# A change to a kernel

A Trainium2 kernel in raw Bass. Each change is traced through the code before it is run; then its result is given, and at the end why.

## The inputs

From the reference program:

~~~python
D_MODEL = 2048
BATCH = 1
SEQ = 256
DEPTH = 1
ATT_HEAD_DIM = 128
ATT_HEADS_PER_GROUP = 8
DILATION_GROUPS = ((128, 1), (512, 4), (2048, 16))
N_ATT_GROUPS = len(DILATION_GROUPS)
ATT_GROUP_WIDTH = ATT_HEADS_PER_GROUP * ATT_HEAD_DIM
ROPE_DIM = ATT_HEAD_DIM // 4
ROPE_THETA = 500000.0
ATT_BLOCK = 128
RET_HEADS = 8
RET_QK_DIM = D_MODEL // 16
RET_V_DIM = 2 * RET_QK_DIM
RET_CHUNK = 128
RET_ROT_BASE = 10000.0
N_EXPERT_GROUPS = 4
EXPERTS_PER_GROUP = 8
N_EXPERTS = N_EXPERT_GROUPS * EXPERTS_PER_GROUP
TOP_K = 2
EXPERT_HIDDEN = D_MODEL // 4
MOE_BLOCK = 128
ALPHA = (2.0 * DEPTH) ** 0.25
BETA = (8.0 * DEPTH) ** -0.25
LN_EPS = 1e-5
NEG_INF = -1e30
IN_SPLITS = (N_ATT_GROUPS * ATT_GROUP_WIDTH,) * 3 + (RET_HEADS * RET_QK_DIM,) * 2 + (RET_HEADS * RET_V_DIM,) * 2 + (D_MODEL,) * 2
IN_WIDTH = sum(IN_SPLITS)
kernel_name = "hybrid_dilated_attn_retention_hmoe_deepnorm"
_drawn_inputs = setup_inputs
def setup_inputs(seed: int = 0) -> dict:
    key = jax.random.key(seed)
    ks = jax.random.split(key, 17)
    f32 = jnp.float32
    L, D = DEPTH, D_MODEL
    nrm = lambda k, shape, scale: jax.random.normal(k, shape, f32) * scale
    return {
        "x": nrm(ks[0], (BATCH, SEQ, D), 1.0),
        "positions": jnp.broadcast_to(jnp.arange(SEQ, dtype=jnp.int32), (BATCH, SEQ)),
        "w_in": nrm(ks[1], (L, D, IN_WIDTH), D ** -0.5),
        "w_branch_attn": nrm(ks[2], (L, ATT_GROUP_WIDTH, D), ATT_GROUP_WIDTH ** -0.5),
        "w_branch_ret": nrm(ks[3], (L, RET_HEADS * RET_V_DIM, D), (RET_HEADS * RET_V_DIM) ** -0.5),
        "w_out": nrm(ks[4], (L, D, D), BETA * D ** -0.5),
        "ln1_scale": 1.0 + nrm(ks[5], (L, D), 0.02),
        "ln1_bias": nrm(ks[6], (L, D), 0.02),
        "w_group_router": nrm(ks[7], (L, D, N_EXPERT_GROUPS), D ** -0.5),
        "b_group_router": nrm(ks[8], (L, N_EXPERT_GROUPS), 0.01),
        "w_expert_router": nrm(ks[9], (L, N_EXPERT_GROUPS, D, EXPERTS_PER_GROUP), D ** -0.5),
        "b_expert_router": nrm(ks[10], (L, N_EXPERT_GROUPS, EXPERTS_PER_GROUP), 0.01),
        "w_expert_gate": nrm(ks[11], (L, N_EXPERTS, D, EXPERT_HIDDEN), D ** -0.5),
        "w_expert_up": nrm(ks[12], (L, N_EXPERTS, D, EXPERT_HIDDEN), D ** -0.5),
        "w_expert_down": nrm(ks[13], (L, N_EXPERTS, EXPERT_HIDDEN, D), BETA * EXPERT_HIDDEN ** -0.5),
        "ln2_scale": 1.0 + nrm(ks[14], (L, D), 0.02),
        "ln2_bias": nrm(ks[15], (L, D), 0.02),
    }
def setup_inputs(seed=0):
    import zlib
    import numpy as np
    out = dict(_drawn_inputs(seed))
    spreads = {}
    factors = {'b_group_router': 18.636, 'b_expert_router': 8.0, 'ln2_scale': 7.768, 'ln2_bias': 7.664}
    for name, (base, spread) in spreads.items():
        noise = np.random.default_rng([zlib.crc32(name.encode()), seed]).standard_normal(out[name].shape)
        drawn = base * np.exp(spread * noise) if base else spread * noise
        out[name] = __import__('jax').numpy.asarray(drawn.astype(out[name].dtype))
    for name, factor in factors.items():
        out[name] = (out[name] * factor).astype(out[name].dtype)
    return out
~~~

## The kernel

This version passes the check below. Parts that the changes do not touch are left out, as marked.

~~~python
import math
from contextlib import ExitStack
import numpy as np
import concourse.bass as bass
from concourse import mybir
F32 = mybir.dt.float32
F32R = mybir.dt.float32r
I32 = mybir.dt.int32
ALU = mybir.AluOpType
ACT = mybir.ActivationFunctionType
AX_X = mybir.AxisListType.X
P = 128
SEQ = 256
TOK = SEQ // P
D = 2048
KD = D // P
CH = 512
# ... lines 18 to 27 left out
NE, NGRP, EPG = 32, 4, 8
HID = 512
KH = HID // P
ROWS = 64
ASSIGN = SEQ * 2
MORE = ASSIGN // ROWS
ALPHA = 2.0 ** 0.25
# ... lines 35 to 54 left out
TPC = KD // KT
# ... lines 56 to 65 left out
READ = {c: TPC * c + TPC - 1 + LAG for c in range(NC)}
# ... lines 67 to 89 left out
KQ = 8
# ... lines 91 to 93 left out
QS = KD // KQ
X_BANKS = 6
X_AFTER = ((0,), (1,), (2, 3), (4, 5), (6, 7))
ANGLES_AT, TRIG_AT, TABLES_AT = (4, 5, 6), 7, 8
EARLY = {14: 2, 30: 0}
ROUTER_AT = (3, 4, 5, 6, 7, 8, 9)
WR_LOADS = 1 + NGRP + 2 * 2 + 2
Z_TURN = {10: 0, 18: 1, 26: 2}
# ... lines 102 to 108 stand in the diff
C_INV = C_ID + P
NI = ROT_A + ROT_R
C_FIRST = C_INV + NI
C_TRI = C_FIRST
C_QS = C_TRI + P
C_KS = C_QS + 2 * TOK * HH
C_MASK = C_KS + 2 * TOK * HH
C_END = C_MASK + KEYS
R_IOTA = 0
R_U = R_IOTA + ASSIGN
R_ONE = R_U + P
R_E = R_ONE + P
R_P = R_E + NE
R_ROW = R_P + 1
R_ID = R_ROW + 1
R_END = R_ID + P
def constants():
# ... lines 126 to 150 left out
    route[:, R_IOTA:R_IOTA + ASSIGN] = np.arange(ASSIGN)
# ... lines 152 to 155 left out
    route[:, R_ROW] = t % ROWS
    route[:, R_ID:R_ID + P] = np.eye(P)
    return first, route
def build(nc, x, positions, w_in, w_branch_attn, w_branch_ret, w_out, ln1_scale, ln1_bias,
# ... lines 160 to 168 left out
    XH = at("XH", 0, [KD, SEQ], F32R)
    XL = at("XL", 16, [KD, SEQ], F32R)
# ... lines 171 to 190 left out
    ON = at("ON", 203.2, [TOK, DH])
# ... lines 192 to 198 left out
    RS = at("RS", 206.85, [TOK])
    EPS = at("EPS", 207.75, [TOK])
    BST = at("BST", 206.9, [TOK, 6])
    MV = at("MV", 206.95, [TOK, 2])
# ... lines 203 to 216 left out
    MT = at("MT", 164, [KD, SEQ])
    MH = at("MH", 0, [KD, SEQ], F32R)
    ML = at("ML", 16, [KD, SEQ], F32R)
    Z = at("Z", 180, [TOK, D])
# ... lines 221 to 224 left out
    ZHL = at("ZHL", 4, [KD, 2, TOK, P], F32R)
    XT = at("XT", 0, [KD, ASSIGN + ROWS])
    RC = at("RC", 196, [R_END])
    WR = at("WR", 199.75, [KD, NGRP + NE])
    WST = at("WST", 188, [4, NGRP, 4 * EPG])
    WSG = at("WSG", 190, [4, 4 * NGRP])
    WRB = at("WRB", 190.25, [KD, NGRP + NE])
    LSN = at("LSN", 192.55, [2, KD])
    RCC = at("RCC", 192.7, [2, NGRP + NE])
    LSB = at("LSB", 202.05, [2, KD])
    BR_B = at("BR_B", 202.2, [NGRP + NE])
    SEL = at("SEL", 60, [TOK, ASSIGN], F32R)
    SELF = at("SELF", 48, [TOK, ASSIGN])
# ... lines 238 to 240 left out
    RSTD1 = at("RSTD1", 202.7, [TOK])
    NHF = at("NHF", 202.75, [TOK])
    NMR = at("NMR", 202.82, [TOK])
# ... lines 244 to 272 left out
    START = small("START", [NE])
# ... lines 274 to 277 left out
    XPOS = small("XPOS", [2, TOK])
    YPOS = small("YPOS", [2, TOK])
    BLK = at("BLK", 54.25, [TOK, NE])
    VAL = small("VAL", [4])
    ITAB = small("ITAB", [2 * MORE + 1 + NE], I32)
    XE = at("XE", 36, [KD, ROWS])
# ... lines 284 to 286 left out
    HT = at("HT", 46, [KH, ROWS])
    YH = at("YH", 48, [2 * CH], F32R)
    YL = at("YL", 52, [2 * CH], F32R)
    S1B = at("S1B", 64, [D])
    B1B = at("B1B", 72, [D])
    S2B = at("S2B", 64, [D])
    B2B = at("B2B", 72, [D])
    DIAG = at("DIAG", 56, [2, 2 * TOK, P])
# ... lines 295 to 297 left out
    YPR = at("YPR", 176, [2 * SEQ])
    WTR = at("WTR", 178, [2 * SEQ])
# ... lines 300 to 303 left out
    PBASE = at("PBASE", 200.3, [1])
    WROW = at("WROW", 200.4, [1])
    PS = ctx.enter_context(nc.psum_tensor("PS", [P, 8, CH], F32))
# ... lines 307 to 309 left out
    def sem(name):
        return ctx.enter_context(nc.semaphore(name))
    raw_landed = [sem(f"raw_landed{i}") for i in range(RING)]
    hi_done, lo_done, tile_used = sem("hi_done"), sem("lo_done"), sem("tile_used")
    sums_read = sem("sums_read")
    x_landed = [sem(f"x_landed{q}") for q in range(4)]
    warm_ready = sem("warm_ready")
    pos_landed, c_landed, m_landed = sem("pos_landed"), sem("c_landed"), sem("m_landed")
    x_turned, x_high, x_low, red_done, trig_done = (sem("x_turned"), sem("x_high"), sem("x_low"),
                                                    sem("red_done"), sem("trig_done"))
    nat_ready, rotated, g_used = sem("nat_ready"), sem("rotated"), sem("g_used")
    turned, turn_read = sem("turned"), sem("turn_read")
    scored, masked, exped = sem("scored"), sem("masked"), sem("exped")
    p_turned, pt_act, pt_dve, o_done, o_norm = (sem("p_turned"), sem("pt_act"), sem("pt_dve"),
                                                sem("o_done"), sem("o_norm"))
    r_scored, r_masked, r_done, r_stats, r_rstd, r_norm, r_turned, r_read = (
        sem("r_scored"), sem("r_masked"), sem("r_done"), sem("r_stats"), sem("r_rstd"),
        sem("r_norm"), sem("r_turned"), sem("r_read"))
    b_high, b_low, m_ready, m_turned, m_read = (sem("b_high"), sem("b_low"), sem("m_ready"),
                                                sem("m_turned"), sem("m_read"))
    y_read, xc_landed, z_done = sem("y_read"), sem("xc_landed"), sem("z_done")
    m_high, m_low = sem("m_high"), sem("m_low")
    rc_landed, wr_landed, ln_stats, ln_rstd, nmr_ready = (
        sem("rc_landed"), sem("wr_landed"), sem("ln_stats"), sem("ln_rstd"), sem("nmr_ready"))
    router_ready, cc_sums, cc_read, z3_done, zt_turned, zt_read, lg_sums = (
# ... lines 335 to 348 stand in the diff
        sem("xe_ready"), sem("tanh_done"), sem("h_ready"),
        sem("h_turned"), sem("ht_ready"))
    y_act, y_dve, g_ready, spread, added = (sem("y_act"), sem("y_dve"), sem("g_ready"),
                                            sem("spread"), sem("added"))
    s1_landed, s2_landed, scaled, c_stats, c_rstd, rows_done, stored = (
        sem("s1_landed"), sem("s2_landed"), sem("scaled"), sem("c_stats"), sem("c_rstd"),
        sem("rows_done"), sem("stored"))
    x_rows = x.rearrange("b (t p) d -> p (b t) d", p=P)
    out_rows = out.rearrange("b (t p) d -> p (b t) d", p=P)
    w_in_k = w_in.rearrange("l (k p) n -> p (l k) n", p=P)
    w_a_k = w_branch_attn.rearrange("l (k p) n -> p (l k) n", p=P)
    w_r_k = w_branch_ret.rearrange("l (k p) n -> p (l k) n", p=P)
    w_o_k = w_out.rearrange("l (k p) n -> p (l k) n", p=P)
    gate_w = w_expert_gate.rearrange("l e (j p k) h -> p (l e) j (k h)", p=P, k=KQ)
# ... lines 363 to 369 stand in the diff
        eng.wait_ge(lo_done, tile + 1)
        eng.dma_start(RAW[:, i % RING], src).then_inc(raw_landed[i % RING], 16)
    def split_high(act, tile, i, turn):
        act.wait_ge(raw_landed[i % RING], (turn + i // RING) * 16 + 16)
        act.wait_ge(tile_used, tile + 1)
        act.activation(WH[:, i % RING], RAW[:, i % RING], ACT.Copy).then_inc(hi_done, 1)
    def split_low(dve, tile, i):
        dve.wait_ge(hi_done, tile + 1)
        dve.tensor_tensor(WL[:, i % RING], RAW[:, i % RING], WH[:, i % RING].bitcast(F32),
                          ALU.subtract).then_inc(lo_done, 1)
    def multiply_tile(pe, tile, i, high, low, k0, bank, first, last):
        pe.wait_ge(lo_done, tile + RING + 1)
        for j in range(KT):
            for t in range(TOK):
                hs, ls = (s[:, k0 + j, t * P:(t + 1) * P] for s in (high, low))
                wh, wl = WH[:, i % RING, j], WL[:, i % RING, j]
                end = last and j == KT - 1
                pe.matmul(PS[:, bank + t], hs, wh, start=first and j == 0, stop=False)
                pe.matmul(PS[:, bank + t], hs, wl, start=False, stop=False)
                mm = pe.matmul(PS[:, bank + t], ls, wh, start=False, stop=end)
# ... lines 390 to 393 left out
    def _(sp):
# ... lines 395 to 398 left out
        for half in range(2):
            for c, (_, _, col, step) in enumerate(CHUNKS):
# ... lines 401 to 431 left out
        def load_router(m):
# ... lines 433 to 437 left out
            elif m <= NGRP:
# ... lines 439 to 441 left out
            else:
# ... lines 443 to 446 left out
                sp.dma_start(LSB[:, m - NGRP - 1].rearrange("p (j k) -> p j k", k=KQ),
                             v.rearrange("l (j p k) -> p (l j) k", p=P, k=KQ),
# ... lines 449 to 464 left out
        for n in range(OUT):
            j, i = divmod(n, TPC)
            load_tile(sp, T3 + n, n, w_o_k[:, KT * i:KT * i + KT, j * CH:(j + 1) * CH])
            if n == 12:
                sp.wait_ge(m_low, KD)
# ... lines 470 to 473 left out
            if n == 11:
                sp.wait_ge(m_turned, 8)
                sp.dma_start(RC[:], route_consts).then_inc(rc_landed, 16)
            if n in LATE:
                if n == 10:
                    sp.wait_ge(y_read, 8)
                load_slot(0, 0, LATE[n])
        sp.wait_ge(tile_used, T4 + RING)
        sp.dma_start(S1B[:], ln1_scale.broadcast_to((P, D))).then_inc(s1_landed, 16)
        sp.dma_start(B1B[:], ln1_bias.broadcast_to((P, D))).then_inc(s1_landed, 16)
        load_gate_up(1, 1)
        with sp.Fori(0, NE - 2) as i:
# ... lines 486 to 492 stand in the diff
        n_more = sp.value_load(ITAB[0:1, 2 * MORE:2 * MORE + 1], min_val=0, max_val=MORE)
        with sp.If(n_more > 0):
            with sp.Fori(0, MORE) as i:
                with sp.If(i < n_more):
                    sp.wait_ge(d_used, (NE + 1) * (UNITS - GU))
                    expert = sp.value_load(ITAB[0:1, bass.ds(i, 1)], min_val=0, max_val=NE - 1)
                    load_gate_up(i + NE, expert)
                    load_down(i + NE, expert)
        for n in range(2 * TOK):
            sp.wait_ge(rows_done, n + 1)
            t, c0 = n // 2, (n % 2) * 2 * CH
            sp.dma_start(out_rows[:, t, c0:c0 + 2 * CH], Z[:, t, c0:c0 + 2 * CH]).then_inc(stored, 16)
        sp.wait_ge(stored, 16 * 2 * TOK)
    @block.tensor
    def _(pe):
# ... lines 508 to 510 left out
        def keep_busy(bank, count, ones, zeros):
            for _ in range(count):
                pe.matmul(PS[:, bank], ones, zeros, start=True, stop=True)
        pe.wait_ge(warm_ready, 1)
        keep_busy(0, 3, SM[:, 0:P], SM[:, P:P + CH])
# ... lines 516 to 545 left out
        def att_turn(half, h):
            pe.wait_ge(exped, half * HH + h + 1)
            for n in range(9):
                bank, col = (S0, n) if n < 3 else (S1 + (n - 3) // 4, (n - 3) % 4)
                mm = pe.transpose(PS[:, bank, col * P:(col + 1) * P], SM[:, n * P:(n + 1) * P], ident)
            mm.then_inc(p_turned, 1)
        def att_values(half, h):
# ... lines 553 to 555 left out
            for t in range(TOK):
                terms = [(g, k) for g in range(NG) for k in range(t + 1)]
                for n, (g, k) in enumerate(terms):
# ... lines 559 to 604 left out
        for half in range(2):
            for p in range(TILES):
# ... lines 607 to 629 left out
                for n, (q, kind, a, t) in enumerate(TURNS):
# ... lines 631 to 639 left out
        for n in range(BR):
            j, a, i = branch_tile(n)
            if i == 0:
                if j:
                    pe.wait_ge(y_read, 2 * (j - 1) + (1 if a else 2))
                elif a:
# ... lines 646 to 658 left out
        rid = RC[:, R_ID:R_ID + P]
        NR = NGRP + NE
        def turn_z(j, t):
            for b in range(4):
                mm = pe.transpose(PS[:, 6 + t, b * P:(b + 1) * P],
                                  Z[:, t, j * CH:(j + 1) * CH].rearrange("p (c b) -> p b c", b=4)[:, b], rid)
# ... lines 665 to 671 left out
        for n in range(OUT):
# ... lines 673 to 698 left out
            if n == CC_AT:
                pe.wait_ge(zt_read, TOK)
                pe.matmul(PS[:, 6, 0:2 * NR], RC[:, R_ONE:R_ONE + P], RCC[:].rearrange("p m n -> p (m n)"),
# ... lines 702 to 704 left out
        upper, ones = RC[:, R_U:R_U + P], RC[:, R_ONE:R_ONE + P]
# ... lines 706 to 709 left out
            pe.wait_ge(zt_read, 3 * TOK + t + 1)
            logits_of(3, t)
        keep_busy(2, FILL, rid, RC[:, R_IOTA:R_IOTA + CH])
        pe.wait_ge(assigned, 1)
        pe.matmul(PS[:, 1, PL:PL + 2 * NE], upper, AC[:].rearrange("p t e -> p (t e)"), start=True, stop=False)
        pe.matmul(PS[:, 1, PL + NE:PL + 2 * NE], ones, AC[:, 0], start=False, stop=False)
        pe.matmul(PS[:, 1, PL:PL + 2 * NE], ones, CUM[:].rearrange("p t e -> p (t e)"), start=False,
                  stop=True).then_inc(placed, 1)
# ... lines 718 to 746 stand in the diff
            mm.then_inc(xt_sums, 1)
        def gate_up(item, q, rows, more=False):
            for m in range(2):
                pe.wait_ge(w_landed[2 * q + m], item * 16 + (32 if more and q == 0 else 16))
            for j in range(KQ):
                k = KQ * q + j
                for m in range(2):
                    mm = pe.matmul(PS[m * ROWS:(m + 1) * ROWS, 0], rows[:, k, 0:ROWS],
                                   W[:, 2 * q + m, j * HID:(j + 1) * HID], start=k == 0, stop=k == KD - 1)
            mm.then_inc(gu_used, 2)
        def turn_hidden(item):
            for b in range(KH):
                mm = pe.transpose(PS[:, 1, b * ROWS:(b + 1) * ROWS],
                                  HB[0:ROWS].rearrange("p (c b) -> p b c", b=KH)[:, b],
                                  RC[0:ROWS, R_ID:R_ID + ROWS])
            mm.then_inc(h_turned, 1)
        def turn_hidden_more(item):
            pe.wait_ge(h_ready, item + 1)
            for b in range(KH):
                mm = pe.matmul(PS[:, 1, b * ROWS:(b + 1) * ROWS],
                               HB[0:ROWS].rearrange("p (c b) -> p b c", b=KH)[:, b],
                               RC[0:ROWS, R_ID:R_ID + ROWS], start=True, stop=True)
            mm.then_inc(h_turned, 1)
        def down(item, blocks, first=False, last=False, more=False):
            slot = 0 if last else GU
            for b in blocks:
# ... lines 773 to 776 left out
                if b % KB2 == 0:
                    pe.wait_ge(w_landed[slot + b // KB2], item * 16 + (32 if last else 0 if more else 16))
                for n in range(2):
                    for m in range(2):
                        col = (b % KB2) * D + (2 * m + n) * CH
                        mm = pe.matmul(PS[m * ROWS:(m + 1) * ROWS, 2 + n], HT[:, b],
# ... lines 783 to 786 left out
        def spread_rows(item, t):
            if t == 0:
                pe.wait_ge(g_ready, item + 1)
            for n in range(2):
                pe.wait_ge(added, item * 4 + (2 * t + n + 1))
                for part, y, ready in ((0, YH, y_act), (1, YL, y_dve)):
                    if t == 0:
                        pe.wait_ge(ready, item * 2 + (n + 1))
                    for m in range(2):
                        mm = pe.matmul(PS[:, 4 + 2 * n + m], GS[m * ROWS:(m + 1) * ROWS, t * P:(t + 1) * P],
# ... lines 797 to 828 stand in the diff
            pe.wait_ge(h_ready, i + 2)
            pe.wait_ge(xe_ready, i + 3)
            gate_up(i + 2, 0, XE)
            turn_hidden(i + 1)
            spread_rows(i, 0)
            gate_up(i + 2, 1, XE)
            spread_rows(i, 1)
            down(i + 1, range(KH))
        pe.wait_ge(h_ready, NE)
        turn_hidden(NE - 1)
        down(NE - 1, (0, 1), last=True)
        spread_rows(NE - 2, 0)
        down(NE - 1, (2,), last=True)
        spread_rows(NE - 2, 1)
        down(NE - 1, (3,), last=True)
        for t in range(TOK):
            spread_rows(NE - 1, t)
        n_more = pe.value_load(ITAB[0:1, 2 * MORE:2 * MORE + 1], min_val=0, max_val=MORE)
        with pe.If(n_more > 0):
            with pe.Fori(0, MORE) as i:
                with pe.If(i < n_more):
                    pe.wait_ge(xe_ready, i + (NE + 1))
                    for q in range(QS):
                        gate_up(i + NE, q, XE, more=True)
# ... lines 853 to 857 left out
    def _(act):
# ... lines 859 to 861 left out
        def high_x(b):
            act.wait_ge(x_turned, b + 1)
            act.activation(XH[:, 2 * b:2 * b + 2].rearrange("p k n -> p (k n)"), PS[:, 2 + b % X_BANKS],
                           ACT.Copy).then_inc(x_high, 1)
        def read_chunk(half, c):
# ... lines 867 to 869 left out
            if c in NATS:
# ... lines 871 to 873 left out
                elif before:
                    act.wait_ge(g_used, half * len(GRS) + GRS.index(before[-1]) + 1)
                if kind == "gr":
                    act.activation(TH[:], src, ACT.Tanh, scale=0.5)
                act.activation(NAT[:], src, ACT.Copy).then_inc(nat_ready, 1)
            elif kind == "va":
                act.activation(VA[:, g], src, ACT.Copy).then_inc(sums_read, 1)
            elif kind == "vr":
                act.activation(VR[:, g], src, ACT.Copy).then_inc(sums_read, 1)
            else:
                dst = GT[:, half:half + 1, g // 2, :, (g % 2) * CH:(g % 2 + 1) * CH]
                act.activation(dst.rearrange("p o t n -> p (o t) n"), src, ACT.Tanh,
                               scale=0.5).then_inc(sums_read, 1)
        def read_turn(half, n, kind, a, t):
# ... lines 888 to 896 left out
            act.activation(dst, src, ACT.Copy).then_inc(turn_read, 1)
        def att_exp(half, h):
            act.wait_ge(masked, half * HH + h + 1)
            act.activation(SM[:, 0:NG * P], SM[:, 0:NG * P], ACT.Exp, bias=NM[:, 0:1],
                           accum_out=SUM[:, 0:1])
            act.activation(SM[:, NG * P:KEYS], SM[:, NG * P:KEYS], ACT.Exp, bias=NM[:, 1:2],
                           accum_out=SUM[:, 1:2]).then_inc(exped, 1)
        def att_pt(half, h):
            act.wait_ge(p_turned, half * HH + h + 1)
            act.activation(PT[:, NG * P:KEYS], PS[:, S1:S2 + 1].rearrange("p b n -> p (b n)")[:, 0:NG * SEQ],
                           ACT.Copy).then_inc(pt_act, 1)
        def ret_read(half, h):
            act.wait_ge(r_turned, half * HH + h + 1)
            act.activation(RT[:, half * 2 * HH + 2 * h:half * 2 * HH + 2 * h + 2].rearrange("p f n -> p (f n)"), PS[:, S2],
                           ACT.Copy).then_inc(r_read, 1)
        def branch_high(q):
            for k in (2 * q, 2 * q + 1):
                high, src = (OH[:, k], OT[:, k]) if k < HEADS else (RH[:, k - HEADS], RT[:, k - HEADS])
                act.activation(high, src, ACT.Copy).then_inc(b_high, 1)
        for half in range(2):
            for p in range(TILES):
# ... lines 918 to 931 left out
                for n, (q, kind, a, t) in enumerate(TURNS):
# ... lines 933 to 944 left out
        def read_merged(j, t):
            act.wait_ge(m_turned, TOK * j + t + 1)
            act.activation(MT[:, 4 * j:4 * j + 4, t * P:(t + 1) * P],
                           PS[:, S0 + t].rearrange("p (b n) -> p b n", b=4),
                           ACT.Copy, scale=0.5).then_inc(m_read, 1)
        def merged_high(q):
            for k in (2 * q, 2 * q + 1):
                act.activation(MH[:, k], MT[:, k], ACT.Copy).then_inc(m_high, 1)
# ... lines 953 to 966 left out
        for n in range(OUT):
# ... lines 968 to 973 left out
                merged_high(M_PAIRS[n])
            if n in Z_COPY:
                act.wait_ge(zt_turned, TOK * (Z_COPY[n] + 1))
                if Z_COPY[n]:
                    act.wait_ge(lg_sums, TOK * Z_COPY[n])
                for t in range(TOK):
                    act.activation(ZTJ[t][:], PS[:, 6 + t], ACT.Copy).then_inc(zt_read, 1)
        for t in range(TOK):
# ... lines 982 to 993 stand in the diff
        act.activation(V2[:], V2[:], ACT.Exp).then_inc(v_exp, 1)
        def hidden_tanh(item):
# ... lines 996 to 1009 stand in the diff
                           ACT.Copy).then_inc(ht_ready, 1)
        def y_high(item):
            act.wait_ge(d_used, (item + 2) * (UNITS - GU))
            act.wait_ge(w_ready, item + 1)
            for n in range(2):
                act.activation(YH[:, n * CH:(n + 1) * CH], PS[:, 2 + n], ACT.Copy,
                               scale=WROW[:, 0:1]).then_inc(y_act, 1)
        with act.Fori(0, NE - 1) as i:
            hidden_copy(i)
            hidden_tanh(i + 1)
# ... lines 1020 to 1022 left out
        n_more = act.value_load(ITAB[0:1, 2 * MORE:2 * MORE + 1], min_val=0, max_val=MORE)
        with act.If(n_more > 0):
            with act.Fori(0, MORE) as i:
                with act.If(i < n_more):
                    hidden_tanh(i + NE)
# ... lines 1028 to 1030 left out
    def _(dve):
        dve.memset(SM[:, 0:P + CH], 0.0).then_inc(warm_ready, 1)
        def angles(part):
            if part == 0:
# ... lines 1035 to 1045 left out
            c2 = float(np.float32(math.floor((2 * math.pi - c1) * 2 ** 21) / 2 ** 21))
            c3 = 2 * math.pi - c1 - c2
            if part == 1:
                whole = 1.5 * 2.0 ** 23
                dve.tensor_scalar(TURN[:], TURN[:], whole, whole, ALU.add, ALU.subtract)
# ... lines 1051 to 1055 left out
            if part == 2:
# ... lines 1057 to 1070 left out
        def low_x(b):
            dve.wait_ge(x_high, b + 1)
            dve.tensor_tensor(XL[:, 2 * b:2 * b + 2].rearrange("p k n -> p (k n)"), PS[:, 2 + b % X_BANKS],
                              XH[:, 2 * b:2 * b + 2].rearrange("p k n -> p (k n)").bitcast(F32),
                              ALU.subtract).then_inc(x_low, 1)
        def rotate(half, c):
# ... lines 1077 to 1081 left out
            def rows(tab, a, b):
                return tab[:, :, None, a:b].broadcast_to((P, TOK, HH, b - a))
            dve.tensor_tensor(tmp[:, :, :, 0:n], nat[:, :, :, n:2 * n], rows(sin, 0, n), ALU.mult)
            dve.tensor_tensor(tmp[:, :, :, n:2 * n], nat[:, :, :, 0:n], rows(sin, n, 2 * n), ALU.mult)
            dve.drain()
            dve.tensor_tensor(nat[:, :, :, 0:2 * n], nat[:, :, :, 0:2 * n], rows(cos, 0, 2 * n), ALU.mult)
            dve.drain()
            last = dve.tensor_tensor(nat[:, :, :, 0:2 * n], nat[:, :, :, 0:2 * n], tmp[:, :, :, 0:2 * n],
                                     ALU.add)
            if kind in ("qa", "ka"):
                last.then_inc(rotated, 1)
# ... lines 1093 to 1105 left out
        def att_mask(half, h):
# ... lines 1107 to 1110 left out
            for t, (a, b, src) in enumerate((
# ... lines 1112 to 1121 left out
        def att_norm(half, h):
            dve.wait_ge(o_done, half * HH + h + 1)
            for t in range(TOK):
                last = dve.tensor_scalar(ON[:, t], PS[:, S0, t * P:(t + 1) * P], RS[:, t:t + 1], None, ALU.mult)
            last.then_inc(o_norm, 1)
# ... lines 1127 to 1132 left out
        def ret_norm(half, h):
# ... lines 1134 to 1137 left out
            for t in range(TOK):
                last = dve.bn_aggr(MV[:, t], BST[:, t])
            last.then_inc(r_stats, 1)
            dve.wait_ge(r_rstd, half * HH + h + 1)
            for t in range(TOK):
                dve.tensor_scalar(RN[:, t], PS[:, S1, t * RV:(t + 1) * RV], MV[:, t, 0:1], RSTD[:, t:t + 1],
                                  ALU.subtract, ALU.mult)
# ... lines 1145 to 1148 left out
        def branch_low(q):
            for k in (2 * q, 2 * q + 1):
# ... lines 1151 to 1153 left out
                dve.tensor_tensor(low, src, high.bitcast(F32), ALU.subtract).then_inc(b_low, 1)
# ... lines 1155 to 1206 left out
        def router_weights(m):
            if m == 0:
                dve.wait_ge(wr_landed, 16 * WR_LOADS)
                raw = WSG[:].rearrange("p j (b g) -> p (j b) g", b=4)
                for w, v in ((WR, 0), (WRB, 1)):
                    dve.tensor_tensor(w[:, :, 0:NGRP], raw, LSN[:, v, :, None].broadcast_to((P, KD, NGRP)), ALU.mult)
            elif m <= 4:
                ks = slice(4 * (m - 1), 4 * m)
                raw = WST[:, m - 1].rearrange("p g (b e) -> p b g e", b=4)
                for w, v in ((WR, 0), (WRB, 1)):
                    dve.tensor_tensor(w[:, ks, NGRP:NR].rearrange("p b (g e) -> p b g e", g=NGRP), raw,
                                      LSN[:, v, ks, None, None].broadcast_to((P, 4, NGRP, EPG)), ALU.mult)
# ... lines 1219 to 1229 left out
        def residual(j):
# ... lines 1231 to 1234 left out
            dve.scalar_tensor_tensor(Z[:, :, j * CH:(j + 1) * CH], XC[:], ALPHA,
                                     PS[:, out_pair(j):out_pair(j) + 2], ALU.mult, ALU.add).then_inc(z_done, 1)
            dve.drain()
            for t in range(TOK):
                dve.bn_stats(BS1[:, t, j], Z[:, t, j * CH:(j + 1) * CH])
        def merged_low(q):
            for k in (2 * q, 2 * q + 1):
                dve.wait_ge(m_high, k + 1)
                dve.tensor_tensor(ML[:, k], MT[:, k], MH[:, k].bitcast(F32), ALU.subtract).then_inc(m_low, 1)
# ... lines 1244 to 1258 left out
        for t in range(TOK):
            dve.scalar_tensor_tensor(Z[:, t, 3 * CH:D], XC[:, t], ALPHA, PS[:, out_pair(3) + t], ALU.mult,
# ... lines 1261 to 1263 left out
        for t in range(TOK):
            dve.bn_stats(BS1[:, t, 3], Z[:, t, 3 * CH:D])
        dve.drain()
        for t in range(TOK):
            last = dve.bn_aggr(MV1[:, t], BS1[:, t].rearrange("p j s -> p (j s)"))
        last.then_inc(ln_stats, 1)
        dve.wait_ge(ln_rstd, 1)
        dve.scalar_tensor_tensor(NMR[:], MV1[:, :, 0], -1.0, RSTD1[:], ALU.mult, ALU.mult).then_inc(nmr_ready, 1)
        dve.drain()
        for t in range(TOK):
            dve.scalar_tensor_tensor(LOGB[:, t], CC[:, 0], NMR[:, t:t + 1], CC[:, 1], ALU.mult, ALU.add)
        dve.drain()
        for t in range(TOK):
            dve.wait_ge(lg_sums, 3 * TOK + t + 1)
            dve.scalar_tensor_tensor(LOG[:, t], PS[:, 4 + t, 0:NR], RSTD1[:, t:t + 1], LOGB[:, t], ALU.mult, ALU.add)
# ... lines 1279 to 1281 left out
        def row(c0, n):
            return RC[:, c0:c0 + n][:, None, :].broadcast_to((P, TOK, n))
        def first_max(vals, n, top, index, tmp):
# ... lines 1285 to 1288 left out
            dve.scalar_tensor_tensor(tmp, tmp, float(n), row(R_E, n), ALU.mult, ALU.add)
# ... lines 1290 to 1293 left out
        dve.tensor_tensor(GOH[:], row(R_E, NGRP), over(GIX, NGRP), ALU.not_equal)
        dve.tensor_tensor(G4[:], LOG[:, :, 0:NGRP], over(GMX, NGRP), ALU.subtract).then_inc(g_max, 1)
# ... lines 1296 to 1303 left out
        dve.tensor_tensor(A[:, 0], row(R_E, NE), over(IX[:, 0], NE), ALU.is_equal)
        dve.tensor_tensor(LATER[:, 0], row(R_E, NE), over(IX[:, 0], NE), ALU.is_gt)
# ... lines 1306 to 1308 left out
        first_max(E32B[:], NE, V2[:], IX[:, 1], T32[:])
        dve.tensor_tensor(A[:, 1], row(R_E, NE), over(IX[:, 1], NE), ALU.is_equal)
        dve.tensor_tensor(LATER[:, 1], row(R_E, NE), over(IX[:, 1], NE), ALU.is_gt)
        dve.tensor_tensor(V2[:], V2[:], V1[:], ALU.subtract).then_inc(v_diff, 1)
        dve.drain()
        dve.tensor_tensor(AC[:], A[:, 0], A[:, 1], ALU.add)
        dve.tensor_tensor(LATER[:, 0], LATER[:, 0], LATER[:, 1], ALU.add)
        dve.drain()
# ... lines 1317 to 1326 stand in the diff
            dve.drain()
            dve.tensor_reduce(dst[:].rearrange("p n t -> p (n t)"),
                              PICK[:].rearrange("p n t e -> p (n t) e"), AX_X, ALU.add)
            dve.drain()
# ... lines 1331 to 1349 stand in the diff
        dve.tensor_scalar(WT[:, 0], V2[:], 1.0, None, ALU.add)
        dve.drain()
        dve.tensor_tensor(WT[:, 0], WT[:, 0], GSUM[:], ALU.mult)
        dve.drain()
        dve.reciprocal(WT[:, 0], WT[:, 0])
        dve.drain()
        dve.tensor_tensor(WT[:, 1], WT[:, 0], V2[:], ALU.mult)
        dve.drain()
# ... lines 1358 to 1372 left out
        dve.tensor_tensor(RANK[:], places, over_tiles(START), ALU.subtract)
        dve.tensor_scalar(NOV[:], NS[:], float(ROWS), None, ALU.is_gt)
        dve.drain()
        for b in range(2, SEQ // ROWS):
            dve.scalar_tensor_tensor(NOV[:], NS[:], float(b * ROWS), NOV[:], ALU.is_gt, ALU.add)
# ... lines 1378 to 1380 left out
        dve.tensor_scalar(BLK[:], RANK[:], float(ROWS), None, ALU.is_ge)
        dve.tensor_scalar(PA[:], OVS[:], float(NE - 1), None, ALU.add)
        dve.drain()
        dve.tensor_tensor(PA[:], PA[:], RC[:, R_E:R_E + NE], ALU.subtract)
# ... lines 1385 to 1387 left out
        dve.tensor_tensor(BLK[:], BLK[:], row(R_E, NE), ALU.add)
        dve.drain()
        dve.scalar_tensor_tensor(BLK[:], BLK[:], float(ROWS), RANK[:], ALU.mult, ALU.add)
        dve.drain()
        pick(YPOS, BLK[:])
        ident = RC[:, R_ID:R_ID + P]
        for f, v in enumerate((YPOS, WT)):
            for n in range(2):
                for t in range(TOK):
                    last = dve.tensor_scalar(DIAG[:, f, TOK * n + t], ident, v[:, n, t:t + 1], None, ALU.mult)
        last.then_inc(diag_ready, 1)
        pidx = RC[:, R_P:R_P + 1]
# ... lines 1400 to 1404 left out
        dve.tensor_tensor(PB[:], PA[:], RC[:, R_E:R_E + NE], ALU.mult)
        dve.drain()
        dve.tensor_reduce(VAL[:, 0:1], PB[:], AX_X, ALU.add)
        dve.drain()
        dve.tensor_scalar(PB[:], OVS[:], pidx, -1.0, ALU.subtract, ALU.add)
        dve.drain()
        dve.scalar_tensor_tensor(PB[:], PB[:], -float(ROWS), START[:], ALU.mult, ALU.add)
        dve.drain()
        dve.tensor_tensor(PB[:], PB[:], PA[:], ALU.mult)
# ... lines 1414 to 1426 stand in the diff
            dve.drain()
            dve.scalar_tensor_tensor(HB[0:ROWS], SG[0:ROWS], 0.5, PS[ROWS:2 * ROWS, 0], ALU.mult,
                                     ALU.mult).then_inc(h_ready, 1)
        def row_weights(item):
            dve.drain()
            dve.tensor_scalar(PBASE[:], PBASE[:], float(ROWS), None, ALU.add)
            dve.drain()
            dve.tensor_scalar(HIT[:].rearrange("p n t -> p (n t)"), YPR[:], PBASE[:, 0:1], None, ALU.is_equal)
            dve.drain()
            dve.tensor_tensor(HITW[:].rearrange("p n t -> p (n t)"), HIT[:].rearrange("p n t -> p (n t)"),
                              WTR[:], ALU.mult)
# ... lines 1438 to 1442 left out
        def y_low(item):
            for n in range(2):
                dve.wait_ge(y_act, item * 2 + (n + 1))
                dve.scalar_tensor_tensor(YL[:, n * CH:(n + 1) * CH], PS[:, 2 + n], WROW[:, 0:1],
                                         YH[:, n * CH:(n + 1) * CH].bitcast(F32), ALU.mult,
                                         ALU.subtract).then_inc(y_dve, 1)
        def add_rows(item, t):
            for n in range(2):
                dve.wait_ge(spread, item * 4 + (2 * t + n + 1))
                z = Z[:, t].rearrange("p (m n c) -> p n m c", m=2, n=2)[:, n]
                dve.tensor_tensor(z, PS[:, 4 + 2 * n:6 + 2 * n], z, ALU.add).then_inc(added, 1)
        def row_stats(t):
            dve.drain()
            for j in range(4):
                dve.bn_stats(BS2[:, t, j], Z[:, t, j * CH:(j + 1) * CH])
            dve.drain()
# ... lines 1459 to 1464 stand in the diff
        with dve.Fori(0, NE - 2) as i:
            y_low(i)
            add_rows(i, 0)
            hidden(i + 2)
            row_weights(i + 1)
            add_rows(i, 1)
            row_tokens(i + 1)
        y_low(NE - 2)
# ... lines 1473 to 1480 left out
        n_more = dve.value_load(ITAB[0:1, 2 * MORE:2 * MORE + 1], min_val=0, max_val=MORE)
        with dve.If(n_more > 0):
            with dve.Fori(0, MORE) as i:
# ... lines 1484 to 1493 left out
        for t in range(TOK):
            for h in range(2):
                cols = slice(h * 2 * CH, (h + 1) * 2 * CH)
                dve.scalar_tensor_tensor(Z[:, t, cols], Z[:, t, cols], MV2[:, t, 0:1], S2B[:, cols],
                                         ALU.subtract, ALU.mult)
# ... lines 1499 to 1501 left out
            for h in range(2):
                cols = slice(h * 2 * CH, (h + 1) * 2 * CH)
                dve.scalar_tensor_tensor(Z[:, t, cols], Z[:, t, cols], RSTD2[:, t:t + 1], B2B[:, cols],
                                         ALU.mult, ALU.add).then_inc(rows_done, 1)
    @block.gpsimd
    def _(pool):
        pool.memset(EPS[:], LN_EPS)
        pool.drain()
        def rstd(var, tmp, dst, half_neg, wait, value, done):
            pool.wait_ge(wait, value)
            pool.tensor_tensor(tmp, var, EPS[:, 0:tmp.shape[1]], ALU.add)
            pool.drain()
            pool.tensor_tensor(dst, tmp, half_neg, ALU.pow).then_inc(done, 1)
        for half in range(2):
            for h in range(HH):
                rstd(MV[:, :, 1], VE[:], RSTD[:], HALFN[:], r_stats, half * HH + h + 1, r_rstd)
# ... lines 1518 to 1548 stand in the diff
                with pool.If(i < n_more):
                    row = pool.value_load(ITAB[0:1, bass.ds(i + MORE, 1)], min_val=0, max_val=ASSIGN)
                    pool.wait_ge(gu_used, i * GU + (NE + 1) * GU)
                    take(i + NE, row)
            pool.wait_ge(c_stats, 2 * TOK)
        for t in range(TOK):
            rstd(MV2[:, t:t + 1, 1], VE2[:, t:t + 1], RSTD2[:, t:t + 1], NHF[:, t:t + 1], c_stats, t + 1, c_rstd)
    ctx.close()
_INS = ["x", "positions", "w_in", "w_branch_attn", "w_branch_ret", "w_out", "ln1_scale", "ln1_bias",
# ... lines 1558 to 1575 left out
~~~

## The check

Each version is built for the chip and then run in the instruction-level simulator with its race detector on. The run must end, and the outputs must be finite and agree with the reference within bounds. A version can fail by a data race, a semaphore race, a deadlock, NaN or inf, wrong values, a read of memory that it has not written, or a refusal by the build. The simulator fills memory that was never written with NaN and refuses most reads of bytes that still belong to an earlier tile.

## Change 1, to the kernel above

~~~diff
--- before.py
+++ after.py
@@ -102,7 +102,7 @@
 Z_COPY = {n + 2: j for n, j in Z_TURN.items()}
 Z_LOGIT = {n + 4: j for n, j in Z_TURN.items()}
 CC_AT = 16
-FILL = 6
+FILL, FILL_SORT = 7, 5
 LATE = {10: 1, 13: 3, 16: 4, 19: 5}
 KEYS = NG * P + NG * SEQ
 C_ID = 0
@@ -335,14 +335,13 @@
         sem("router_ready"), sem("cc_sums"), sem("cc_read"), sem("z3_done"), sem("zt_turned"), sem("zt_read"),
         sem("lg_sums"))
     z_high, z_norm, z_low = sem("z_high"), sem("z_norm"), sem("z_low")
-    placed, counts_read, diag_ready, row_sums, row_read = (sem("placed"), sem("counts_read"),
-                                                           sem("diag_ready"), sem("row_sums"),
-                                                           sem("row_read"))
+    placed, counts_read, diag_ready, row_sums = (sem("placed"), sem("counts_read"), sem("diag_ready"),
+                                                 sem("row_sums"))
     g_max, g_exp, v_diff, v_exp, assigned, counted, val_ready, row_done, table_ready = (
         sem("g_max"), sem("g_exp"), sem("v_diff"), sem("v_exp"), sem("assigned"), sem("counted"),
         sem("val_ready"), sem("row_done"), sem("table_ready"))
-    sel_ready, xt_sums, xt_stored, pad_done = sem("sel_ready"), sem("xt_sums"), sem("xt_stored"), sem("pad_done")
-    xe_sums, xe_stored = sem("xe_sums"), sem("xe_stored")
+    sel_ready, xt_sums, xt_stored = sem("sel_ready"), sem("xt_sums"), sem("xt_stored")
+    starts_ready = sem("starts_ready")
     w_landed = [sem(f"w_landed{c}") for c in range(UNITS)]
     gu_used, d_used, w_ready = sem("gu_used"), sem("d_used"), sem("w_ready")
     xe_ready, tanh_done, h_ready, h_turned, ht_ready = (
@@ -363,7 +362,7 @@
     up_w = w_expert_up.rearrange("l e (j p k) h -> p (l e) j (k h)", p=P, k=KQ)
     down_w = w_expert_down.rearrange("l e (p u b) d -> p (l e) u (b d)", u=UNITS - GU, b=KB2)
     def by_place(row):
-        return row.rearrange("p (j c k) -> p j k c", j=QS, k=KQ)
+        return row.rearrange("p (c k) -> p k c", k=KQ)
     def turn_index(kind, a, t=0):
         return next(n for n, (_, kd, b, u) in enumerate(TURNS) if (kd, b, u) == (kind, a, t))
     def load_tile(eng, tile, i, src):
@@ -486,7 +485,7 @@
             load_gate_up(i + 2, i + 2)
             load_down(i + 1, i + 1)
         load_last_down(NE - 1)
-        sp.wait_ge(scaled, TOK)
+        sp.wait_ge(scaled, 1)
         sp.dma_start(S2B[:], ln2_scale.broadcast_to((P, D))).then_inc(s2_landed, 16)
         sp.dma_start(B2B[:], ln2_bias.broadcast_to((P, D))).then_inc(s2_landed, 16)
         sp.wait_ge(table_ready, 1)
@@ -718,29 +717,18 @@
         pe.matmul(PS[:, 7, PST:PST + NE], ones, CUM[:, 0], start=True, stop=True)
         pe.matmul(PS[:, 7, PNS:PNS + NE], ones, AC[:, 0], start=True, stop=False)
         pe.matmul(PS[:, 7, PNS:PNS + NE], ones, AC[:, 1], start=False, stop=True).then_inc(counted, 1)
-        def gather_first(k):
-            bank = 2 + k % 6
-            if k >= 6:
-                pe.wait_ge(xe_stored, k - 5)
-            elif bank == 7:
-                pe.wait_ge(counts_read, 1)
-            for t in range(TOK):
-                if k == 0:
-                    pe.wait_ge(sel_ready, t + 1)
-                    pe.wait_ge(z_low, TOK)
-                for part in range(2):
-                    mm = pe.matmul(PS[:, bank, 0:ROWS], ZHL[:, k, part, t], SEL[:, t, 0:ROWS],
-                                   start=t == 0 and part == 0, stop=t == 1 and part == 1)
-            mm.then_inc(xe_sums, 1)
+        keep_busy(2, FILL_SORT, rid, RC[:, R_IOTA:R_IOTA + CH])
         def sort_rows(k):
             bank = 2 + k % 6
             if k >= 6:
                 pe.wait_ge(xt_stored, k - 5)
-            else:
-                pe.wait_ge(xe_stored, KD)
+            elif bank == 7:
+                pe.wait_ge(counts_read, 1)
+            if k % KQ == 0:
+                pe.wait_ge(z_low, TOK * (k // KQ + 1))
             for t in range(TOK):
                 if k == 0:
-                    pe.wait_ge(sel_ready, TOK + t + 1)
+                    pe.wait_ge(sel_ready, t + 1)
                 for part in range(2):
                     mm = pe.matmul(PS[:, bank], ZHL[:, k, part, t], SEL[:, t],
                                    start=t == 0 and part == 0, stop=t == 1 and part == 1)
@@ -797,32 +785,24 @@
                                        y[m * ROWS:(m + 1) * ROWS, n * CH:(n + 1) * CH],
                                        start=part == 0, stop=part == 1)
                 mm.then_inc(spread, 1)
-        for k in range(KD):
-            gather_first(k)
         for q in range(QS):
-            pe.wait_ge(xe_stored, KQ * (q + 1))
-            gate_up(0, q, XE)
-        for c in range(8):
-            sort_rows(2 * c)
-            sort_rows(2 * c + 1)
-            if c in (0, 1):
-                pe.wait_ge(diag_ready, 1)
-                if c:
-                    pe.wait_ge(row_read, 1)
-                pe.matmul(PS[:, 1], ones, DIAG[:, c].rearrange("p a n -> p (a n)"), start=True,
-                          stop=True).then_inc(row_sums, 1)
-            if c == 2:
-                pe.wait_ge(row_read, 2)
-                pe.wait_ge(val_ready, 1)
-                pe.matmul(PS[0:1, 1, 0:MORE], VAL[:, 0:1], rid[:, 0:MORE], start=True, stop=True)
-                pe.matmul(PS[0:1, 1, MORE:2 * MORE], VAL[:, 1:2], rid[:, 0:MORE], start=True, stop=True)
-                pe.matmul(PS[0:1, 1, 2 * MORE:2 * MORE + 1], VAL[:, 2:3], rid[:, 0:1], start=True,
-                          stop=True).then_inc(row_done, 1)
-        pe.wait_ge(table_ready, 1)
+            for k in range(KQ * q, KQ * q + KQ):
+                sort_rows(k)
+            pe.wait_ge(xt_stored, KQ * (q + 1))
+            gate_up(0, q, XT)
         pe.wait_ge(h_ready, 1)
         pe.wait_ge(xe_ready, 2)
         gate_up(1, 0, XE)
         turn_hidden(0)
+        pe.wait_ge(diag_ready, 1)
+        for f in range(2):
+            pe.matmul(PS[:, 4 + f], ones, DIAG[:, f].rearrange("p a n -> p (a n)"), start=True,
+                      stop=True).then_inc(row_sums, 1)
+        pe.wait_ge(val_ready, 1)
+        pe.matmul(PS[0:1, 6, 0:MORE], VAL[:, 0:1], rid[:, 0:MORE], start=True, stop=True)
+        pe.matmul(PS[0:1, 6, MORE:2 * MORE], VAL[:, 1:2], rid[:, 0:MORE], start=True, stop=True)
+        pe.matmul(PS[0:1, 6, 2 * MORE:2 * MORE + 1], VAL[:, 2:3], rid[:, 0:1], start=True,
+                  stop=True).then_inc(row_done, 1)
         gate_up(1, 1, XE)
         down(0, range(KH), first=True)
         with pe.Fori(0, NE - 2) as i:
@@ -982,12 +962,14 @@
             act.wait_ge(zt_turned, 3 * TOK + t + 1)
             act.activation(ZT3[:, t], PS[:, 6 + t], ACT.Copy).then_inc(zt_read, 1)
         act.wait_ge(nmr_ready, 1)
-        for t in range(TOK):
-            act.activation(Z[:, t], Z[:, t], ACT.Identity, bias=NMR[:, t:t + 1],
-                           scale=RSTD1[:, t:t + 1]).then_inc(z_norm, 1)
-            act.wait_ge(z_norm, t + 1)
-            act.activation(ZHL[:, :, 0, t].rearrange("p (j k) c -> p j k c", j=QS), by_place(Z[:, t]),
-                           ACT.Copy).then_inc(z_high, 1)
+        for j in range(QS):
+            cols = slice(j * KQ * P, (j + 1) * KQ * P)
+            for t in range(TOK):
+                act.activation(Z[:, t, cols], Z[:, t, cols], ACT.Identity, bias=NMR[:, t:t + 1],
+                               scale=RSTD1[:, t:t + 1]).then_inc(z_norm, 1)
+                act.wait_ge(z_norm, TOK * j + t + 1)
+                act.activation(ZHL[:, KQ * j:KQ * j + KQ, 0, t], by_place(Z[:, t, cols]),
+                               ACT.Copy).then_inc(z_high, 1)
         act.wait_ge(g_max, 1)
         act.activation(G4[:], G4[:], ACT.Exp).then_inc(g_exp, 1)
         act.wait_ge(v_diff, 1)
@@ -996,14 +978,10 @@
             act.wait_ge(gu_used, item * GU + 2 * GU)
             act.activation(TG[0:ROWS], PS[0:ROWS, 0], ACT.Tanh, scale=0.5).then_inc(tanh_done, 1)
         for k in range(KD):
-            act.wait_ge(xe_sums, k + 1)
-            act.activation(XE[:, k], PS[:, 2 + k % 6, 0:ROWS], ACT.Identity, bias=LSB[:, 1, k:k + 1],
-                           scale=LSB[:, 0, k:k + 1]).then_inc(xe_stored, 1)
-        hidden_tanh(0)
-        for k in range(KD):
             act.wait_ge(xt_sums, k + 1)
             act.activation(XT[:, k, 0:ASSIGN], PS[:, 2 + k % 6], ACT.Identity, bias=LSB[:, 1, k:k + 1],
                            scale=LSB[:, 0, k:k + 1]).then_inc(xt_stored, 1)
+        hidden_tanh(0)
         def hidden_copy(item):
             act.wait_ge(h_turned, item + 1)
             act.activation(HT[:].rearrange("p b n -> p (b n)"), PS[:, 1, 0:KH * ROWS],
@@ -1317,10 +1295,13 @@
         for t in range(TOK):
             last = dve.tensor_tensor(CUM[:, t], LATER[:, 0, 0], LATER[:, 0, 1], ALU.add)
         last.then_inc(assigned, 1)
-        dve.wait_ge(z_high, 2)
-        dve.tensor_tensor(ZHL[:, :, 1, 1].rearrange("p (j k) c -> p j k c", j=QS), by_place(Z[:, 1]),
-                          ZHL[:, :, 0, 1].rearrange("p (j k) c -> p j k c", j=QS).bitcast(F32),
-                          ALU.subtract).then_inc(z_low, 1)
+        def low_half(j):
+            ks, cols = slice(KQ * j, KQ * j + KQ), slice(j * KQ * P, (j + 1) * KQ * P)
+            for t in range(TOK):
+                dve.wait_ge(z_high, TOK * j + t + 1)
+                dve.tensor_tensor(ZHL[:, ks, 1, t], by_place(Z[:, t, cols]), ZHL[:, ks, 0, t].bitcast(F32),
+                                  ALU.subtract).then_inc(z_low, 1)
+        low_half(0)
         def pick(dst, src):
             for n in range(2):
                 dve.tensor_tensor(PICK[:, n], src, A[:, n], ALU.mult)
@@ -1331,19 +1312,25 @@
         dve.wait_ge(placed, 1)
         places = PS[:, 1, PL:PL + TOK * NE].rearrange("p (t e) -> p t e", t=TOK)
         pick(XPOS, places)
-        def select(cols):
-            iota = RC[:, R_IOTA + cols.start:R_IOTA + cols.stop]
-            for t in range(TOK):
-                dve.tensor_scalar(SELF[:, t, cols], iota, XPOS[:, 0, t:t + 1], None, ALU.is_equal)
-            dve.drain()
-            for t in range(TOK):
-                dve.scalar_tensor_tensor(SEL[:, t, cols], iota, XPOS[:, 1, t:t + 1], SELF[:, t, cols], ALU.is_equal,
-                                         ALU.add).then_inc(sel_ready, 1)
-        select(slice(0, ROWS))
+        for t in range(TOK):
+            dve.tensor_scalar(SELF[:, t], RC[:, R_IOTA:R_IOTA + ASSIGN], XPOS[:, 0, t:t + 1], None, ALU.is_equal)
+            dve.drain()
+            dve.scalar_tensor_tensor(SEL[:, t], RC[:, R_IOTA:R_IOTA + ASSIGN], XPOS[:, 1, t:t + 1],
+                                     SELF[:, t], ALU.is_equal, ALU.add).then_inc(sel_ready, 1)
         dve.wait_ge(counted, 1)
         dve.tensor_copy(START[:], PS[:, 7, PST:PST + NE])
         dve.tensor_copy(NS[:], PS[:, 7, PNS:PNS + NE]).then_inc(counts_read, 1)
-        select(slice(ROWS, ASSIGN))
+        low_half(1)
+        dve.drain()
+        dve.tensor_copy(ITAB[0:1, 2 * MORE + 1:2 * MORE + 1 + NE], START[0:1]).then_inc(starts_ready, 1)
+        dve.wait_ge(s1_landed, 32)
+        for t in range(TOK):
+            dve.scalar_tensor_tensor(Z[:, t], Z[:, t], ALPHA, S1B[:], ALU.mult, ALU.mult)
+        dve.drain()
+        for t in range(TOK):
+            last = dve.scalar_tensor_tensor(Z[:, t], B1B[:], ALPHA, Z[:, t], ALU.mult, ALU.add)
+        last.then_inc(scaled, 1)
+        dve.drain()
         dve.wait_ge(g_exp, 1)
         dve.tensor_reduce(GSUM[:], G4[:], AX_X, ALU.add)
         dve.wait_ge(v_exp, 1)
@@ -1414,13 +1401,6 @@
         dve.drain()
         dve.tensor_reduce(VAL[:, 1:2], PB[:], AX_X, ALU.add)
         dve.tensor_reduce(VAL[:, 2:3], NOV[:], AX_X, ALU.add).then_inc(val_ready, 1)
-        for f, rows in enumerate((YPR, WTR)):
-            dve.wait_ge(row_sums, f + 1)
-            dve.tensor_copy(rows[:], PS[:, 1]).then_inc(row_read, 1)
-        dve.wait_ge(row_done, 1)
-        dve.tensor_copy(ITAB[0:1, 0:2 * MORE + 1], PS[0:1, 1, 0:2 * MORE + 1])
-        dve.tensor_copy(ITAB[0:1, 2 * MORE + 1:2 * MORE + 1 + NE], START[0:1]).then_inc(table_ready, 1)
-        dve.tensor_scalar(PBASE[:], RC[:, R_ROW:R_ROW + 1], float(-ROWS), None, ALU.add)
         def hidden(item):
             dve.wait_ge(tanh_done, item + 1)
             dve.scalar_tensor_tensor(SG[0:ROWS], TG[0:ROWS], 1.0, PS[0:ROWS, 0], ALU.add, ALU.mult)
@@ -1459,6 +1439,12 @@
             dve.bn_aggr(MV2[:, t], BS2[:, t].rearrange("p j s -> p (j s)")).then_inc(c_stats, 1)
         dve.sem_inc(added, 2)
         hidden(0)
+        for f, rows in enumerate((YPR, WTR)):
+            dve.wait_ge(row_sums, f + 1)
+            dve.tensor_copy(rows[:], PS[:, 4 + f])
+        dve.wait_ge(row_done, 1)
+        dve.tensor_copy(ITAB[0:1, 0:2 * MORE + 1], PS[0:1, 6, 0:2 * MORE + 1]).then_inc(table_ready, 1)
+        dve.tensor_scalar(PBASE[:], RC[:, R_ROW:R_ROW + 1], float(-ROWS), None, ALU.add)
         hidden(1)
         row_weights(0)
         row_tokens(0)
@@ -1518,31 +1504,18 @@
         rstd(MV1[:, :, 1], VE1[:], RSTD1[:], NHF[:], ln_stats, 1, ln_rstd)
         def take(item, row):
             pool.tensor_copy(XE[:], XT[:, :, bass.ds(row, ROWS)]).then_inc(xe_ready, 1)
-        pool.wait_ge(z_high, 1)
-        pool.tensor_tensor(ZHL[:, :, 1, 0].rearrange("p (j k) c -> p j k c", j=QS), by_place(Z[:, 0]),
-                           ZHL[:, :, 0, 0].rearrange("p (j k) c -> p j k c", j=QS).bitcast(F32),
-                           ALU.subtract).then_inc(z_low, 1)
-        pool.wait_ge(s1_landed, 32)
-        for v in (S1B, B1B):
-            pool.tensor_scalar(v[:], v[:], ALPHA, None, ALU.mult)
-        pool.wait_ge(z_low, 2)
-        pool.drain()
-        for t in range(TOK):
-            pool.tensor_tensor(Z[:, t], Z[:, t], S1B[:], ALU.mult)
-        pool.drain()
-        for t in range(TOK):
-            pool.tensor_tensor(Z[:, t], Z[:, t], B1B[:], ALU.add).then_inc(scaled, 1)
         for q in range(4):
             pool.wait_ge(xt_sums, 4 * (q + 1))
             pool.memset(XT[:, 4 * q:4 * q + 4, ASSIGN:ASSIGN + ROWS], 0.0)
         pool.drain()
-        pool.wait_ge(table_ready, 1)
+        pool.wait_ge(starts_ready, 1)
         pool.wait_ge(xt_stored, KD)
         pool.sem_inc(xe_ready, 1)
         with pool.Fori(1, NE) as e:
             row = pool.value_load(ITAB[0:1, bass.ds(e + (2 * MORE + 1), 1)], min_val=0, max_val=ASSIGN)
             pool.wait_ge(gu_used, e * GU + GU)
             take(e, row)
+        pool.wait_ge(table_ready, 1)
         n_more = pool.value_load(ITAB[0:1, 2 * MORE:2 * MORE + 1], min_val=0, max_val=MORE)
         with pool.If(n_more > 0):
             with pool.Fori(0, MORE) as i:
~~~

### Trace

1. Inventory, in diff order.
- `FILL` 6→7, new `FILL_SORT = 5`: dummy matmuls, bank 2.
- Semaphores `row_read`, `pad_done`, `xe_sums`, `xe_stored` go; `starts_ready` comes.
- `by_place` now maps a 1024-column half.
- SP waits `scaled` 1 instead of 2.
- PE: `gather_first` goes; `sort_rows` runs per half, `gate_up(0, q, XT)` follows each half; the DIAG sums move to banks 4 and 5 and the table to bank 6, after `turn_hidden(0)`.
- ACT: normalise and high part by halves; the `XE` store goes; `hidden_tanh(0)` follows the XT stores.
- DVE: `low_half`, whole-width `SEL`, early `ITAB` starts, scaling of `Z`; YPR/WTR/ITAB copies after `hidden(0)`.
- Pool: low part and scaling go; `starts_ready` before the takes, `table_ready` after them.

2. `by_place` on `Z[:, t, cols]`: 1024 = 128·8, so column 8c+k goes to (k, c). The weights use `(j p k)` with j outermost, so row j·1024+8p+k is wanted. With j given by `cols`, this matches. The output slice `ZHL[:, KQ*j:KQ*j+KQ, 0, t]` is [128, 8, 128], and the source agrees.

3. `z_norm`: the order (j,t) = (0,0),(0,1),(1,0),(1,1) gives 1, 2, 3, 4, and the wait `TOK * j + t + 1` asks exactly that. `low_half(j)` waits `z_high` 1, 2, then 3, 4. All four `z_low` increments now come from DVE; PE waits 2 at k=0 and 4 at k=8. During `low_half(0)` ACT may write half 1 of `Z` and `ZHL`; columns and k ranges are disjoint.

4. Is `ZHL` overwritten by XT too early? `XT[k]` starts at 2304k bytes, and its 0:512 part ends at 2304k+2048. `ZHL[k]` starts at 4096+2048k.
- Store k=7 ends at 18176, and pad memset q=1 at 18432; `ZHL[8]` starts at 20480. So `low_half(1)` may run beside the first half.
- Store k=15 ends at 36608 and reaches `ZHL[15]`, already read since `xt_sums` is 16.
- Pad q=2 ends at 27648 and reaches k=11 (26624), read once `xt_sums` is 12.
- XT ends at 36864, where XE starts.

The stores for k≥8 follow `z_low` 4 through `xt_sums`, so DVE has finished with those bytes too.

5. Banks of the sort. k=0..5 use 2..7; k=5 meets bank 7, where `START` and `NS` lie, and `pe.wait_ge(counts_read, 1)` covers it. k≥6 waits `xt_stored` k-5: k=6 waits 1, k=15 waits 10. The five dummy matmuls go to bank 2 ahead of sort 0 on the same queue; the earlier FILL already used that bank, and sort 0 clears it with `start`. `RC[:, R_IOTA:R_IOTA + CH]` is 512 columns, all iota.

6. `gate_up(0, q, XT)` waits `xt_stored` 8, then 16, and reads columns 0:64, which ACT stored. Expert 0 starts at place 0, so those are its rows. Bank 0 keeps its group open across the sorting of half 1, which touches banks 2 to 7 only; the Trainium skill confines a `first_mm` clear to the bank and quadrants written. The pads Pool clears lie in columns 512:576.

7. Does the removal of the `XE` store break item counting? Pool's `sem_inc` gives `xe_ready` 1 and take(1) gives 2, for which PE waits before `gate_up(1, 0, XE)`. Take(1) waits `gu_used` 2·GU, the value `hidden_tanh(0)` also takes as item 0 finished. XE has no other writer now.

8. Is there a cycle?
- DVE increments `assigned` before `low_half(0)`; PE's `placed` and `counted` need only that. ACT produces all `z_high` needing only `nmr_ready`, ahead of its `g_max` wait. DVE then makes `sel_ready`, `counts_read` and `z_low` 4.
- DVE waits `s1_landed`: SP issues those loads after `tile_used`, with no wait on DVE's later work printed between.
- `hidden(0)` needs `tanh_done` 1, hence gate_up(0), which PE reaches without `diag_ready`. PE then waits `h_ready` 1, `xe_ready` 2 (Pool needs `starts_ready` only), `diag_ready` and `val_ready`, all issued by DVE before `hidden(0)`. DVE's `row_sums` and `row_done` waits are met before gate_up(1,1).

No cycle shows.

9. Bank 1: `RANK` reads `places` there late. Could `turn_hidden(0)` overwrite it? PE waits `h_ready` 1, which DVE raises in `hidden(0)`, after the whole routing in its strict FIFO. Closed for columns and for collision alike.

10. Banks 4, 5, 6: last sorted contents are k=14, k=15 and k=10, all read by ACT when `xt_stored` is 16, which PE waited for in step 6. DVE copies bank 4 after `row_sums` 1 while PE may write bank 5: other bank. It copies bank 5 after 2, bank 6 after `row_done`. Next writer is `spread_rows(0, 0)`. `added` is already 2 from `dve.sem_inc(added, 2)`, so that wait protects nothing. However `pe.wait_ge(g_ready, item + 1)` and the `y_dve` wait come first; `y_low(0)` stands behind the copies on DVE. So the banks are free by then.

11. `HB`: `hidden(1)` overwrites it. It waits `tanh_done` 2; ACT gets there past `hidden_copy(0)`, which waits `h_turned` 1, so the transposes have read HB.

12. `Z` scaling: `low_half(1)` waits `z_high` 4, so ACT has finished with `Z`; a drain follows before the writes. (Z·ALPHA)·S1B, drain, then B1B·ALPHA+Z equals the old pair of operations. Both operands are legal for VectorE. `last.then_inc(scaled, 1)` is one increment and SP waits 1; only then do S2B/B2B replace S1B/B1B. PSUM adds into `Z` come later on DVE itself.

13. `ITAB`: `START` is copied out of bank 7, then `low_half(1)` and a drain, then the starts go to entries 17..48 with `starts_ready`. Pool reads e+17 for e=1..31, that is 18..48. The later copy writes entries 0..16 only, disjoint bytes, so Pool's running loads do not meet it. Entry 16 is read by SP and Pool after `table_ready`. PE lost its own `table_ready` wait; before its value_load it has waited `y_dve` in `spread_rows`, raised by DVE after the copy. ACT's `y_high` waits `w_ready`; its increment is left out, but WROW depends on `row_weights`, behind the copy.

14. `SEL`: per t, SELF, drain, SEL; PE waits t+1. `SELF` shares 48–52 KiB with `YH`, which ACT writes only after `w_ready`. `PBASE` is set before `row_weights(0)`, which begins with a drain.

15. Weighing: every moved read has a closing line, and no count disagrees. The riskiest new access is the DIAG/table use of banks 4–6 just ahead of `spread_rows`, whose `added` wait is already met; the `g_ready` and `y_dve` waits close it. Second is Pool reading `ITAB` beside DVE's copy, closed by disjoint entries. The forecast is that the version passes.

Verdict before the run: it passes the check (chance of passing: 87 in 100).

### Result

The version passed the check. It also gave the right result on a Trainium2 chip.

## Why change 1 passed

A near version failed with a data race:

~~~text
RaceCondition: Single-core race (core 0)
READ(START_148) without proper synchronization with prior op WRITE(START_148) which is DVE instruction #769, but this READ is only synchronized with DVE instructions through #767.
Prior Instruction I-10550 : DVE TensorCopy wait:S[counted]>=1 out=[dt.float32@START_148_set:[[32, 128], [1, 32]]] in=[dt.float32@PS_set+3584:[[4096, 128], [1, 32]]] 
Current Instruction I-10556 : DVE TensorCopy out=[dt.int32@ITAB_157_set+17:[[49, 1], [1, 32]]] in=[dt.float32@START_148_set:[[32, 1], [1, 32]]]  update:S[starts_ready]++1
~~~

From that version to this one:

~~~diff
--- before.py
+++ after.py
@@ -1322,7 +1322,7 @@
         dve.tensor_copy(NS[:], PS[:, 7, PNS:PNS + NE]).then_inc(counts_read, 1)
         low_half(1)
+        dve.drain()
         dve.tensor_copy(ITAB[0:1, 2 * MORE + 1:2 * MORE + 1 + NE], START[0:1]).then_inc(starts_ready, 1)
         dve.wait_ge(s1_landed, 32)
-        dve.drain()
         for t in range(TOK):
             dve.scalar_tensor_tensor(Z[:, t], Z[:, t], ALPHA, S1B[:], ALU.mult, ALU.mult)
~~~

The place most easily broken is the early copy `dve.tensor_copy(ITAB[0:1, 2 * MORE + 1:2 * MORE + 1 + NE], START[0:1])`. It reads `START`, which the same engine wrote from bank 7 shortly before. In the kernel before the change this copy stood much later, behind many `dve.drain()` lines; the change pulls it forward so that Pool can start on `starts_ready`.

The new `dve.drain()` after `low_half(1)` keeps it right. The near version had that drain only after `dve.wait_ge(s1_landed, 32)`, behind the copy. Its message names the pair: the write of `START_148`, DVE #769, and the `ITAB` read, ordered only through #767. The waits inside `low_half(1)` are on `z_high`, which ACT raises without having waited for the `START` write, so they do not order that write.

In its new place the drain serves both uses: `START` is complete before the copy, and the reads of `Z` in `low_half(1)` are finished before the scaling overwrites `Z`.

The rule comes from the message: queue order on one engine does not order a read after a write. The Trainium skill's VectorE page agrees, but it measured one intervening DVE op as enough to remove the staleness, and here three lie between. The near version on a chip: not run; harm there is doubtful.

The trace in hindsight. Step 13 passed the deciding place: "then `low_half(1)` and a drain", without saying that the drain orders the `START` read; step 12 used it only for `Z`. The reason is thus half stated.

Step 8 is false in "all issued by DVE before `hidden(0)`": `h_ready` 1 is raised by `hidden(0)`. "Pool needs `starts_ready` only" is false too: Pool also waits `xt_sums`, `xt_stored` and `gu_used`.

Step 10 is false in "`g_ready` and `y_dve` wait come first": the first matmuls into banks 4 and 5 wait `g_ready` and `y_act`; `y_dve` comes only for part 1. Step 15 repeats it.

The `g_ready` and `w_ready` increments, and the `gu_used` offset behind step 7's 2·GU, are left out. The result settles those orders for the checker's run.

To carry over. When a read of a small tile is moved forward on the engine that wrote it, check for a drain or a wait on that engine's own completion between write and read; a wait on another engine's semaphore counts only where that engine has waited for the write, directly or through a chain of other engines' waits, as Pool does directly between `ln_stats` and `ln_rstd`.
